# A change to a kernel

A Trainium2 kernel in raw Bass. Each change is traced through the code before it is run; then its result is given, and at the end why.

## The inputs

From the reference program:

~~~python
D_MODEL = 2048
BATCH = 1
SEQ = 512
DEPTH = 1
D_MIX = D_MODEL
D_RNN = D_MIX // 2
RNN_BLOCKS = 16
RNN_BLOCK = D_RNN // RNN_BLOCKS
CONV_WIDTH = 4
LRU_C = 8.0
MLA_HEADS = 8
QK_NOPE = 128
QK_ROPE = 64
V_HEAD = 128
D_ATT = MLA_HEADS * V_HEAD
Q_LORA = 512
KV_LORA = 512
ROPE_THETA = 10000.0
Q_BLOCK = 128
EPS = 1e-6
IN_SPLITS = (D_RNN, D_RNN, Q_LORA, KV_LORA, QK_ROPE, D_ATT)
D_IN = D_RNN + D_RNN + Q_LORA + KV_LORA + QK_ROPE + D_ATT
ADA_SCALE = 0.5
PLE_DIM = 256
A_HEADS = 16
A_KV_GROUPS = 4
A_REP = A_HEADS // A_KV_GROUPS
HEAD_DIM = 64
A_WIDTH = A_HEADS * HEAD_DIM
A_KV_WIDTH = A_KV_GROUPS * HEAD_DIM
CMP_LEN = 32
CMP_STRIDE = 16
CMP_RATIO = CMP_LEN // CMP_STRIDE
SEL_BLOCK = 64
SEL_TOP_N = 16
WINDOW = 512
FORCE_BONUS = 1000.0
B_WIDTH = D_MODEL // 2
B_GROUPS = 8
B_GROUP_DIM = B_WIDTH // B_GROUPS
B_CHUNK = 128
N_BRANCHES = 2
NEG = -1e30
IN_WIDTH = int(sum(IN_SPLITS_2))
SPLIT_IDX = [int(c) for c in np.cumsum(IN_SPLITS_2)[:-1]]
def setup_inputs(seed=0):
    out = dict(first_inputs(seed))
    for name, value in second_inputs(seed + 1).items():
        if name != "x":
            out[name + "_2"] = value
    return out
def setup_inputs(seed=0):
    import zlib
    import numpy as np
    out = dict(_drawn_inputs(seed))
    spreads = {}
    factors = {'b_ada': 5.397,
     'conv_b': 8.0,
     'b_rg_a': 64.0,
     'b_rg_x': 58.193,
     'q_a_norm': 8.0,
     'w_uq': 3.67,
     'kv_a_norm': 8.0,
     'q_norm_nope': 8.0,
     'q_norm_rope': 8.0,
     'k_norm_nope': 8.0,
     'k_norm_rope': 8.0,
     'norm_g_2': 2.845,
     'cmp_pe_k_2': 8.0,
     'cmp_w1_k_2': 4.585,
     'cmp_w2_k_2': 4.825,
     'cmp_pe_v_2': 28.473,
     'ln_v_g_2': 8.0,
     'ln_v_b_2': 32.836,
     'sgu_b_2': 6.259}
    for name, (base, spread) in spreads.items():
        noise = np.random.default_rng([zlib.crc32(name.encode()), seed]).standard_normal(out[name].shape)
        drawn = base * np.exp(spread * noise) if base else spread * noise
        out[name] = __import__('jax').numpy.asarray(drawn.astype(out[name].dtype))
    for name, factor in factors.items():
        out[name] = (out[name] * factor).astype(out[name].dtype)
    return out
~~~

## The kernel

This version passes the check below. Parts that the changes do not touch are left out, as marked.

~~~python
import numpy as np
import concourse.bass as bass
from concourse import mybir
from contextlib import ExitStack
F = mybir.dt.float32
R = mybir.dt.float32r
I32 = mybir.dt.int32
ALU = mybir.AluOpType
ACT = mybir.ActivationFunctionType
AX = mybir.AxisListType
P = 128
NT = 512
# ... lines 13 to 24 left out
for _n, _w in [("c", 16), ("b_ada", 48), ("conv_w", 32), ("conv_b", 8), ("b_rg_a", 8), ("b_rg_x", 8),
               ("lam", 8), ("q_a", 4), ("kv_a", 4), ("qnn", 1), ("qnr", 1), ("knn", 1), ("knr", 1),
               ("norm_g", 16), ("final_g", 16), ("pe_k", 32), ("pe_v", 32), ("invf", 1), ("sgn", 1)]:
# ... lines 28 to 56 left out
        at = out.index(("unit", 8 * m))
# ... lines 58 to 99 left out
    at = 0
# ... lines 101 to 141 left out
    place, before, landed, free = {}, {}, {}, [slot(c) for c in range(NPAIRED - 4, NPAIRED)]
# ... lines 143 to 146 left out
        before[key], had[k] = had.get(k), key
# ... lines 148 to 159 left out
    at, early = [[] for _ in PLAN], {}
# ... lines 161 to 207 left out
class Tally:
# ... lines 209 to 213 left out
    def up(self, sem, key, frees, by):
        self.count[sem] = self.count.get(sem, 0) + by
        if key:
            self.place[key] = (sem, self.count[sem])
        if frees is not None and not self.known:
            self.freed.setdefault(frees, []).append((sem, self.count[sem]))
# ... lines 220 to 222 left out
    def wait_ge(self, sem, v):
        if self.seen.get(sem, 0) < v:
            self.seen[sem] = v
            self.e.wait_ge(self.sems[sem], v)
# ... lines 227 to 246 left out
def build(nc, wst, xt, crow, pos, vec, cst, lrw, w2bd, selb, sgw, rows, pt, x1s, tgs, pls, out):
    ctx = ExitStack()
    with ctx:
        base = -(-nc.sbuf_base // 32) * 32
        made = [0]
        def at(kb, floats, dt=F, name=None):
# ... lines 253 to 266 left out
        def sub(t, i, width=NT):
            return t[:, i * width:(i + 1) * width]
        def half_of(t, i):
            return t[:, 256 * i:256 * i + 256]
        def V(name, i=0, n=1):
            a = VEC[name][0] + i
            return vt[:, a:a + n]
# ... lines 274 to 276 left out
        banks = [ctx.enter_context(nc.psum_tensor(f"bank{i}", [P, NT], F)) for i in range(3)]
# ... lines 278 to 280 left out
        banks.append(ctx.enter_context(nc.psum_tensor("bank7", [P, NT], F)))
# ... lines 282 to 307 left out
        one = area(50, 1, "one", F, P)
# ... lines 309 to 383 left out
        X2 = area(32, 16, "X2")
# ... lines 385 to 393 left out
        compact = [area(x, 1, f"O{x}", F, 4096) for x in (80, 64)]
        last_gate = {(14, 1): half_of(banks[4], 0), (15, 1): half_of(banks[5], 0), (14, 0): half_of(banks[0], 0),
                     (15, 0): half_of(banks[7], 1)}
        PL = [area(x, 1, f"PL{x}") for x in (8, 10, 98)]
        sqc = [area(4 + 2 * i, 1, f"sqc{i}") for i in range(2)]
# ... lines 399 to 411 left out
        SRC = {"m": {"b11": quadrant(MG, 0, 0), "b12": quadrant(MG, 0, 1), "t1": quadrant(MG, 0, 1), "b21": quadrant(MG, 1, 0),
                     "b22": quadrant(MG, 1, 1), "t2": tiles_of(TM2), "t3": tiles_of(TM3),
                     "t4": tiles_of(TM4)},
               "x2": {"b11": quadrant(X2, 0, 0), "b12": quadrant(X2, 0, 1), "t1": tiles_of(TX1), "b21": quadrant(X2, 1, 0),
                      "b22": quadrant(X2, 1, 1), "t2": tiles_of(TX2), "t3": tiles_of(TX3)}}
# ... lines 417 to 436 left out
        for n in (["vec", "cst", "pos", "selb", "lrw", "rows", "sgw", "w2bd", "pt", "x1s", "out"]
# ... lines 438 to 445 left out
                  + ["term_dve", "ada_dve", "mod_dve", "norm_dve", "lo_dve", "rot_dve", "smax_dve", "soft_dve",
                     "pt_dve", "lru_dve", "gate_dve", "res_dve", "cmp_dve", "ln_dve", "sgu_dve", "mg_dve", "out_dve"]
# ... lines 448 to 450 left out
        def up(sem, *key, frees=None, by=1):
            T.up(sem, key, frees, by)
            return S[sem], by
        def done(*key):
            return T.place[key] if T.known else T.place.get(key, ("vec", 0))
# ... lines 456 to 460 left out
        def claim(b, *key):
# ... lines 462 to 464 left out
            return banks[b], T.freed.get(before, []) if T.known and before is not None else []
# ... lines 466 to 480 left out
        def tensor(e):
# ... lines 482 to 484 left out
            def tick():
                for g in list(jobs):
                    if next(g, jobs) is jobs:
# ... lines 488 to 530 left out
            def led(name, st):
                to = [claim(ring("main"), "proj", name, n) for n in range(2)]
                for h in range(2):
                    for n, (o, prior) in enumerate(to):
# ... lines 535 to 653 left out
            def norm_batch(blocks, rope, key):
# ... lines 655 to 666 left out
                def spread(some):
                    to = [claim(ring("side"), "nbc", key, b) for b in some]
                    w.wait_ge(*done("nrs", key))
                    w.wait_ge("selb", 16)
                    for o, prior in to:
                        for f in prior:
                            w.wait_ge(*f)
                    for b, (o, prior) in zip(some, to):
# ... lines 675 to 807 left out
            def recurrence(c):
                yield
                to = [claim(ring("side"), "lru", c, j) for j in range(2)]
                w.wait_ge(*done("conv", c))
                w.wait_ge("lrw", 16 * (c + 1))
                for o, prior in to:
                    for f in prior:
                        w.wait_ge(*f)
                for j, (o, prior) in enumerate(to):
# ... lines 817 to 1057 left out
            def pair_product(name, p, part, st, between=None):
# ... lines 1059 to 1068 left out
                elif part == "a22" and last:
                    o, prior = claim(7, "pw", name, p)
                    w.wait_ge(*done("x3", 13))
# ... lines 1072 to 1095 left out
            def whole_pair(name, st):
                to = {"1": claim(7, "pu", name, 0), "2": claim(2, "pv", name, 0)}
                for part in FIRST_PARTS:
                    c, hi, lo = chunk(name, 0, part)
                    w.wait_ge(*done("whi", c))
                    o, prior = to[part[1]]
# ... lines 1102 to 1123 left out
            def last_sum(t):
# ... lines 1125 to 1127 left out
                w.wait_ge(*done("x3ss", 13))
                w.wait_ge(*done("x3sq", 14, t))
                for i in range(2):
                    for n, src in enumerate((ssc, sqc[0], sqc[1])):
                        if n == 2:
                            w.wait_ge(*done("x3sq", 15, t))
                        m = e.matmul(o[:, i:i + 1], sub(src, 2 * t + i, P), C("ones")[:, 0:1], start=n == 0, stop=n == 2)
                m.then_inc(*up("stat_pe", "x3sum", t))
            def last_spread(t):
                to = [claim((1, 2, 4, 5)[2 * t + a], "x3row", t, a) for a in range(2)]
                w.wait_ge(*done("rbc", t))
                for a, (o, prior) in enumerate(to):
# ... lines 1140 to 1151 left out
        def scalar(e):
# ... lines 1153 to 1155 left out
            def tick():
                for g in list(jobs):
                    if next(g, jobs) is jobs:
                        jobs.remove(g)
            def halves(cs):
                for c in cs:
# ... lines 1162 to 1167 left out
                    if PAIR_BEFORE[c] is not None:
# ... lines 1169 to 1187 left out
            e.activation(sm104, V("c", 0, 16), ACT.Tanh, scale=0.5).then_inc(*up("term_act", "ctanh"))
# ... lines 1189 to 1216 left out
            def small_terms(step):
                s0, s1, s2, s3 = sp_
                if step == 1:
                    e.activation(s0, V("lam", 0, 8), ACT.Abs).then_inc(*up("term_act"))
# ... lines 1221 to 1330 left out
            def norm_batch(rope, key, n):
# ... lines 1332 to 1334 left out
                if NRI_BEFORE[key] is None:
# ... lines 1336 to 1342 left out
            def head(name, n, dst, key, b, before):
# ... lines 1344 to 1349 left out
                if prev is None:
# ... lines 1351 to 1401 left out
            def unit_copy(u, before, PTx, guard):
# ... lines 1403 to 1405 left out
                if before is not None:
# ... lines 1407 to 1423 left out
            def recurrence(c):
                y = sub(YR, c)
                yield
                for j, (g_, hb) in enumerate(((g1, hba), (g2, hbx))):
                    for hd in range(2):
                        at, to = slice(64 * (hd ^ j), 64 * (hd ^ j) + 64), slice(64 * hd, 64 * hd + 64)
# ... lines 1430 to 1433 left out
                        e.activation(g_[to, :], bank("lru", c, hd)[at, :], ACT.Tanh, scale=0.5,
                                     bias=hb[to, c:c + 1]).then_inc(
# ... lines 1436 to 1487 left out
            def weighted(k):
                w.wait_ge(*done("res", "wout1", k))
                w.wait_ge(*done("used", INDEX["wout1", 15, k // 8]))
                e.activation(HT[k][0], sub(X1, k), ACT.Identity, scale=V("norm_g", k)).then_inc(
# ... lines 1492 to 1571 left out
            def attention2():
# ... lines 1573 to 1588 left out
                def copies(u, before):
                    for gb in range(2):
                        w.wait_ge(*done("tr", u, gb, 0))
                        if before is not None:
# ... lines 1593 to 1740 left out
            def tile_free(n):
                if n >= 6:
                    w.wait_ge(*done("x3", n - 4))
# ... lines 1744 to 1751 left out
            def kept_product(p, part):
                src_, n, s = {"a11": ("px", 2 * p, 0), "s1": ("py", 2 * p + 1, 1), "s2": ("px", 2 * p, 1)}[part]
                dst = half_of(tgt[n % 4], s)
# ... lines 1755 to 1757 left out
            def gate_tanh(n):
                if n < 2:
                    w.wait_ge(*done("used", INDEX["pleg", 0, ("a12", "a22")[n]]))
                    if n:
                        w.wait_ge(*done("x3", 0))
# ... lines 1763 to 1767 left out
                w.wait_ge(*done("x3", n - 1))
                e.activation(gate[:, :], tgt[n % 4][:, :], ACT.Tanh, scale=0.5).then_inc(*up("tanh_act", "pg", n))
            def kept_third(p):
                w.wait_ge(*done("prod", "pleg", p, "s3", 1))
                tile_free(2 * p + 1)
                e.activation(half_of(tgt[(2 * p + 1) % 4], 0), bank("px", "pleg", p)[:, 0:256], ACT.Copy).then_inc(
                    *up("prod_act", "prod", "pleg", p, "s3", frees=("px", "pleg", p)))
            def squared(n):
                w.wait_ge(*done("x3", n))
                if n >= 2:
                    w.wait_ge(*done("x3ss", n - 2))
                else:
                    for k in range(8):
                        w.wait_ge(*done("slo", "x2", "t1", k))
                        w.wait_ge(*done("diff", "x2", "t2", k))
                e.activation(sqc[n % 2][:, :], sub(X2, n), ACT.Square).then_inc(*up("sq_act", "x3sq", n))
                if n < SCALED:
                    w.wait_ge(*done("x3sq", n))
                    e.activation(sub(X2, n), sub(X2, n), ACT.Identity, scale=V("final_g", n)).then_inc(
                        *up("out_act", "x3g", n))
            for p in range(8):
                for g, part in enumerate(parts("pleg", p)):
                    if 0 < p < 7 and g == 6:
                        kept_third(p)
                    use()
                    if p == 0 and g == 3:
                        gate_tanh(0)
                    if p == 1 and g == 0:
                        gate_tanh(1)
                    if p == 0:
                        for o, a, b in {0: [("b21", 7, 8), ("b22", 7, 8), ("t2", 7, 8), ("t3", 0, 8)],
                                        1: [("t4", 0, 5), ("t4", 5, 8)], 2: [("t1", 0, 8)]}.get(g, ()):
                            residual(o, a, b)
                        continue
                    if g == 0:
                        if p > 1:
                            gate_tanh(2 * p - 1)
                        squared(2 * p - 2)
                    if part in ("a11", "s1", "s2"):
                        kept_product(p, part)
                    if g == 2:
                        squared(2 * p - 1)
                    if p < 7:
                        if g == 5:
                            gate_tanh(2 * p)
            spare = sm[:, 244:245]
            def last_tanh(n, t):
                w.wait_ge(*done("prod", "pleg", 7, ("s4" if t else "a12") if n == 14 else ("s3" if t else "a22")))
                if n == 14 or t:
                    for part in ("s3", "s4"):
                        w.wait_ge(*done("whi", INDEX["pleg", 7, part]))
                        w.wait_ge(*done("wlo", INDEX["pleg", 7, part]))
                    w.wait_ge(*done("prod", "pleg", 7, "s3" if n == 15 or t == 0 else "s4"))
                e.activation(last_gate[n, t], half_of(tgt[n % 4], t), ACT.Tanh, scale=0.5).then_inc(
                    *up("tanh_act", "pg", n, t))
            def last_square(n, t):
                w.wait_ge(*done("x3", n, t))
                w.wait_ge(*done("x3ss", n - 2))
                e.activation(half_of(sqc[n % 2], t), half_of(sub(X2, n), t), ACT.Square).then_inc(
                    *up("sq_act", "x3sq", n, t))
            def other_table(f):
                w.wait_ge(*now("root_act"))
                e.activation(spare, epsc, f).then_inc(*up("root_act"))
            def last_root(t):
                w.wait_ge(*done("x3sum", t))
                e.activation(rcol[:, 2 * t:2 * t + 2], bank("x3sum", t)[:, 0:2], ACT.Sqrt, scale=1.0 / 2048,
                             bias=epsc).then_inc(*up("root_act", "x3root", t, frees=("x3sum", t)))
            def last_rows(t):
                w.wait_ge(*done("x3row", t, 1))
                e.activation(half_of(rsc, t), bank("x3row", t, 1)[:, 0:256], ACT.Copy).then_inc(
                    *up("out_act", "rsc", t, frees=("x3row", t, 1)))
            last_tanh(14, 1)
            last_square(14, 1)
            last_tanh(15, 1)
            last_square(15, 1)
            other_table(ACT.Sqrt)
            last_root(1)
            other_table(ACT.Tanh)
            last_rows(1)
            last_tanh(14, 0)
# ... lines 1848 to 1853 stand in the diff
                store_half(e, w, 0, n, k)
            assert turn["use"] == len(PLAN)
        def vector(e):
            w = Waits(e, S)
            jobs = []
            def tick():
                for g in list(jobs):
                    if next(g, jobs) is jobs:
                        jobs.remove(g)
            def lower(k, src, st, before):
                w.wait_ge(*done("hhi", st, k))
                for a in before:
                    w.wait_ge(*a)
                e.tensor_tensor(HT[k][1], src, HT[k][0].bitcast(F), ALU.subtract).then_inc(*up("lo_dve", "hlo", st, k))
            e.memset(one[0:1, :], 1.0).then_inc(*up("term_dve", "one"))
            e.memset(epsc, EPS).then_inc(*up("term_dve"))
            e.memset(halfc, 0.5).then_inc(*up("term_dve", "halfc"))
            e.memset(tinyc, 1.3e-35).then_inc(*up("term_dve", "eps"))
            w.wait_ge(*done("ctanh"))
            e.scalar_tensor_tensor(cact, sm104, 1.0, V("c", 0, 16), ALU.add, ALU.mult).then_inc(*up("term_dve"))
            w.wait_ge(*now("term_dve"))
            e.tensor_scalar(cact, cact, 0.5, None, ALU.mult, ALU.bypass).then_inc(*up("term_dve", "cact"))
            w.wait_ge(*done("cact"))
            e.tensor_copy(c32[:, :].rearrange("p (k r) -> p k r", r=32),
                          cact.rearrange("p (k o) -> p k o", o=1).to_broadcast([P, 16, 32])).then_inc(
                *up("term_dve", "c32"))
            def e_lower(i):
                w.wait_ge(*done("hhi", "p", i))
                e.tensor_tensor(HT[14 + i][1], sub(PR, i), HT[14 + i][0].bitcast(F), ALU.subtract).then_inc(
                    *up("lo_dve", "hlo", "p", i))
            def ada_sums(g, j, dst, first, free, last):
                c = INDEX["ada", g, j]
                w.wait_ge(f"raw{slot(c)}", loaded(c))
                w.wait_ge(*done("cact"))
                for kk in range(2):
                    src = slots[slot(c)][:, kk * 512:kk * 512 + 512]
                    cc = cact[:, 2 * j + kk:2 * j + kk + 1]
                    if first and kk == 0:
                        for a in free:
                            w.wait_ge(*a)
                        e.tensor_scalar(dst, src, cc, None, ALU.mult, ALU.bypass).then_inc(*up("ada_dve"))
                    else:
                        w.wait_ge(*now("ada_dve"))
                        e.scalar_tensor_tensor(dst, src, cc, dst, ALU.mult, ALU.add).then_inc(
                            *up("ada_dve", "adadve", c, kk))
                if last:
                    T.place["adaacc", g] = T.place["adadve", c, 1]
            def ada_bias(g, o, frees):
                cols = modc[:, 4 * g:4 * g + 4]
                e.tensor_tensor(cols, o, V("b_ada", 4 * g, 4), ALU.add).then_inc(*up("mod_dve", "mod", g, frees=frees))
            def c_rows(i):
                w.wait_ge(*done("cBt", i))
                e.scalar_tensor_tensor(sub(cB, i), sub(junk, i % 2), 1.0, bank("crow", i)[:, :], ALU.add, ALU.mult).then_inc(
                    *up("term_dve", "cB", i, frees=("crow", i)))
            def scales(g, j):
                c = INDEX["adt", g, j]
                f, i = 2 * g + j // 2, j % 2
                w.wait_ge(f"raw{slot(c)}", loaded(c))
                w.wait_ge(*done("cB", 3))
                w.wait_ge(*done("bsc"))
                w.wait_ge(*now("ada_dve"))
                e.tensor_tensor_reduce(
                    out=junk[:, :], in0=slots[slot(c)], in1=cB[:, 1024 * i:1024 * (i + 1)], scale=0.5,
                    scalar=half[:, 0:1] if i else bsc[:, f:f + 1], op0=ALU.mult, op1=ALU.add,
                    accum_out=modc[:, 16 + f:17 + f] if i else half[:, 0:1]).then_inc(*up("ada_dve", "adt", c))
            def rooted_x(ks):
                for k in ks:
                    w.wait_ge(*done("rsx"))
                    w.wait_ge(f"x{k // 4}", 16)
                    w.wait_ge(*done("xsq", k))
                    e.tensor_tensor(sub(X0, k), sub(X0, k), rsx[:, :], ALU.mult).then_inc(*up("mod_dve", "xr", k))
            def shifts(g):
                w.wait_ge(*done("adacol", g))
                w.wait_ge("vec", 16)
                e.tensor_tensor(modc[:, 2 * g:2 * g + 2], bank("adacol", g)[:, 0:2], V("b_ada", 2 * g, 2), ALU.add).then_inc(
                    *up("mod_dve", "shift", g, frees=("adacol", g)))
            def h_lowers(g):
                for k in range(2 * g, 2 * g + 2):
                    w.wait_ge(*done("hhi", "h", k))
                    w.wait_ge(*done("h", k))
# ... lines 1934 to 1941 left out
            def decay_terms(late):
                L = V("lam", 0, 8)
# ... lines 1944 to 1962 left out
                step(hba, V("b_rg_a", 0, 8), 0.5, None, ALU.mult)
                step(hbx, V("b_rg_x", 0, 8), 0.5, None, ALU.mult, ALU.bypass, "terms")
            def angles():
# ... lines 1966 to 1968 left out
                step(PF[:, :], PF[:, :], V("invf"), None, ALU.mult)
# ... lines 1970 to 1993 left out
            e.tensor_scalar(bsc, V("b_ada", 16, 16), 1.0, None, ALU.add, ALU.bypass).then_inc(*up("term_dve", "bsc"))
# ... lines 1995 to 2003 left out
            def weight_lowers(cs):
                for c in cs:
                    w.wait_ge(*done("whi", c))
                    w.wait_ge(f"raw{slot(c)}", loaded(c))
                    if PAIR_BEFORE[c] is not None:
# ... lines 2009 to 2012 left out
            for item in OPENING:
# ... lines 2014 to 2016 left out
                if item[0] == "adt":
# ... lines 2018 to 2020 left out
                    if (g, j) == (0, 3):
                        w.wait_ge(*done("xroot"))
                        e.reciprocal(rsx[:, :], rsx[:, :]).then_inc(*up("norm_dve", "rsx"))
# ... lines 2024 to 2043 left out
            step(SIN[:, :], SIN[:, :], V("sgn"), None, ALU.mult)
# ... lines 2045 to 2053 left out
            def latent_norm(which, gain, hi, lo, st):
                w.wait_ge(*done("latroot", which))
                e.reciprocal(rsa[which][:, :], rsa[which][:, :]).then_inc(*up("norm_dve", "rsa", which))
                yield
                for i in range(4):
# ... lines 2059 to 2068 left out
                    e.scalar_tensor_tensor(una[i][:, :], sub(LR, 4 * which + i), V(gain, i), rsa[which][:, :], ALU.mult,
                                           ALU.mult).then_inc(*up("norm_dve", "una", which, i))
# ... lines 2071 to 2081 left out
            def norm_batch(blocks, rope, key):
# ... lines 2083 to 2085 left out
                e.reciprocal(rs, rs).then_inc(*up("norm_dve", "nrs", key))
# ... lines 2087 to 2089 left out
                def scaled_rope(b):
# ... lines 2091 to 2095 left out
                    if XN_BEFORE[key, b] is None:
# ... lines 2097 to 2103 left out
                    e.scalar_tensor_tensor(xn, dst, gain, o[:, :], ALU.mult, ALU.mult).then_inc(
                        *up("norm_dve", "nxn", key, b, frees=("nbc", key, b)))
                for b, (dst, gain) in enumerate(blocks):
                    if not rope:
# ... lines 2108 to 2110 left out
                        e.scalar_tensor_tensor(dst, dst, gain, o[:, :], ALU.mult, ALU.mult).then_inc(
                            *up("norm_dve", "head", key, b, frees=("nbc", key, b)))
# ... lines 2113 to 2128 left out
            def heads_of(tiles, i0, gain):
                return [(sub(tiles, i0 + b), V(gain)) for b in range(4)]
            jobs.append(norm_batch([(KR[:, :], V("knr"))], True, "kr"))
# ... lines 2132 to 2144 left out
            def unit_softmax(u, Sx, scale, table, gate, guard):
                mx, nb, rs, ri = smx[:, 0:4], smx[:, 4:8], smx[:, 8:12], smx[:, 12:16]
                before = unit["u"]
                for i in (3, 2, 0, 1):
# ... lines 2149 to 2153 left out
                    if before is not None:
# ... lines 2155 to 2166 left out
                if gate is not None:
# ... lines 2168 to 2176 left out
            def unit_copies(u, before, PTx, guard):
                for j in (1, 2, 3):
# ... lines 2179 to 2183 left out
                    if before is not None:
# ... lines 2185 to 2200 left out
            def recurrence(c):
                y = sub(YR, c)
                cw = [V("conv_w", 8 * j + c) for j in range(4)]
# ... lines 2204 to 2208 left out
                e.tensor_scalar(xc[:, :], o[:, :], cw[3], V("conv_b", c), ALU.mult, ALU.add).then_inc(*up("lru_dve"))
# ... lines 2210 to 2284 left out
            def weighted(k):
# ... lines 2286 to 2288 left out
                e.scalar_tensor_tensor(HT[k][1], sub(X1, k), V("norm_g", k), HT[k][0].bitcast(F), ALU.mult,
# ... lines 2290 to 2306 left out
            e.reciprocal(rsb[:, :], rsb[:, :]).then_inc(*up("norm_dve", "rsb"))
            def rooted(i):
                w.wait_ge(*done("proj", "w2f", i))
                w.wait_ge(*done("rsb"))
                e.tensor_tensor(sub(KC, i + i // 2).rearrange("p (r m) -> p m r", m=32),
                                bank("proj", "w2f", i)[:, :].rearrange("p (m r) -> p m r", r=16),
                                rsb[:, :].rearrange("p (m r) -> p m r", r=16), ALU.mult).then_inc(
                    *up("norm_dve", "kc", i, frees=("proj", "w2f", i)))
            for k in range(16):
# ... lines 2316 to 2320 left out
                e.scalar_tensor_tensor(unb[k][:, :], sub(X1, k), V("norm_g", k), rsb[:, :], ALU.mult,
                                       ALU.mult).then_inc(*up("norm_dve", "unb", k))
# ... lines 2323 to 2401 left out
            def attention2():
# ... lines 2403 to 2408 left out
                def softmax(u, before, t, gate):
                    for gb, i in PAIR_ORDER:
# ... lines 2411 to 2418 left out
                        if before is not None:
# ... lines 2420 to 2440 left out
                def copies(u, before):
                    for j in (1, 2, 3):
                        for gb in range(2):
# ... lines 2444 to 2451 left out
                            if before is not None:
# ... lines 2453 to 2551 left out
            def diff(st, o, a, b):
                raws = MG if st == "m" else X2
# ... lines 2554 to 2667 left out
                    diff("m", "t3", k, k + 1)
                    diff("m", "t2", k, k + 1)
                    diff("m", "t4", k, k + 1)
                elif i % 4 == 0 and i:
                    prep_lo("m", "t2", k, k + 1)
                    prep_lo("m", "t3", k, k + 1)
                if i >= 29:
                    for a in ((0, 2), (4, 6), ())[i - 29]:
                        lower_tiles(a, a + 2, 0)
            for a in range(8, 16, 2):
                lower_tiles(a, a + 2, 1)
            prep_lo("m", "t2", 7, 8)
            prep_lo("m", "t3", 7, 8)
            weight_sum("wout2", 1, "s1")
            diff("m", "t1", 0, 8)
            weight_sum("wout2", 1, "s2")
            def quarter(n, s):
                return half_of(sub(X2, n), s)
            def residual(p, part):
                n0, n1 = blocks_of("wout2", p)
                w.wait_ge(*done("used", INDEX["wout2", p, part]))
                to = {"a11": [(n0, 0)], "s1": [(n1, 1)], "a12": [(n0, 0)], "s2": [(n0, 1)], "s4": [(n0, 1)],
                      "s3": [(n1, 1), (n1, 0)], "a22": [(n1, 0)]}[part]
                of = {"a11": "px", "s1": "py", "a12": "pz", "s2": "px", "s4": "py", "s3": "px", "a22": "pz"}[part]
                before = {"a12": "a11", "s4": "s2", "s3": "s1", "a22": "s3"}.get(part)
                if before:
                    w.wait_ge(*done("prod", "wout2", p, before))
                for n, s in to:
                    if n < 8:
                        w.wait_ge(f"ax{n}", 96 + 16)
                    else:
                        w.wait_ge(f"bx{n - 8}", 16)
                    frees = (of, "wout2", p) if part in ("s4", "a22") or part == "s3" and s == 0 else None
                    e.tensor_tensor(quarter(n, s), bank(of, "wout2", p)[:, 0:256], quarter(n, s), ALU.add).then_inc(
                        *up("prod_dve", "prod", "wout2", p, part, frees=frees))
            def whole_residual(n):
                k = n // 8
                w.wait_ge(*done("used", INDEX["wout2", 0, ("a12", "a22")[k]]))
                w.wait_ge(*(("ax0", 96 + 16), ("bx0", 16))[k])
                e.tensor_tensor(sub(X2, n), bank(("pu", "pv")[k], "wout2", 0)[:, :], sub(X2, n), ALU.add).then_inc(
                    *up("prod_dve", "prod", "wout2", 0, ("s4", "a22")[k], frees=(("pu", "pv")[k], "wout2", 0)))
                T.place["prod", "wout2", 0, ("a12", "s3")[k]] = T.place["prod", "wout2", 0, ("s4", "a22")[k]]
            def next_of(name, p):
                return (name, p + 1) if p < 7 else None
            whole_residual(0)
            prep_lo("m", "t1", 0, 8)
            sum_lo("wout2", 1, "s1")
            weight_sum("wout2", 1, "s3")
            whole_residual(8)
            for p in range(1, 8):
                for g, part in enumerate(PARTS):
                    residual(p, part)
                    to = next_of("wout2", p)
                    if g == 0:
                        sum_lo("wout2", p, "s2")
                        weight_sum("wout2", p, "s4")
                    elif g == 1:
                        sum_lo("wout2", p, "s4")
                        if p == 7:
                            prep_lo("x2", "b11", 0, 7)
                    elif g == 2:
                        sum_lo("wout2", p, "s3")
                        if p == 7:
                            prep_lo("x2", "b12", 0, 7)
                    elif g == 3:
                        if to:
                            weight_sum(*to, "s1")
                        else:
                            prep_lo("x2", "b21", 0, 7)
                    elif g == 4:
                        if to:
                            weight_sum(*to, "s2")
                    elif g == 5:
                        if p == 7:
                            prep_lo("x2", "b11", 7, 8)
                            prep_lo("x2", "b12", 7, 8)
                            continue
                        for o in ("t1", "t2", "t3"):
                            diff("x2", o, 0 if p == 1 else p, p + 1)
                        sum_lo(*to, "s1")
                    elif to:
                        diff("x2", "t4", 0 if p == 1 else p, p + 1)
                        weight_sum(*to, "s3")
            def gated(g, x, m, n, *t):
                w.wait_ge(*done("pg", n, *t))
                w.wait_ge(f"pl{n % 3}", 16 * (n // 3 + 1))
                e.scalar_tensor_tensor(g, g, 1.0, m, ALU.add, ALU.mult).then_inc(*up("out_dve"))
                w.wait_ge(*now("out_dve"))
                for o in ("b21", "b22") if n >= 8 else ("b11", "b12"):
                    w.wait_ge(*done("shi", "x2", o, n % 8))
                    w.wait_ge(*done("slo", "x2", o, n % 8))
                for o in ("t1", "t2", "t3", "t4"):
                    w.wait_ge(*done("diff", "x2", o, n % 8))
                e.scalar_tensor_tensor(x, g, 0.5, x, ALU.mult, ALU.add).then_inc(*up("out_dve", "x3", n, *t))
            def whole_gated(n):
                gated(gate[:, :], sub(X2, n), PL[n % 3][:, :], n)
            def last_gated(n, t):
                gated(last_gate[n, t], half_of(sub(X2, n), t), half_of(PL[n % 3], t), n, t)
            def last_root(t):
                r = rcol[:, 2 * t:2 * t + 2]
                w.wait_ge(*done("x3root", t))
                e.reciprocal(r, r).then_inc(*up("norm_dve"))
                w.wait_ge(*now("norm_dve"))
                for k in range(8):
                    w.wait_ge(*done("shi", "x2", "t3", k))
# ... lines 2773 to 2783 stand in the diff
                    w.wait_ge(*(done("x3", n, t) if n > 13 else done("x3", n)))
                    w.wait_ge(*(done("x3sq", n, t) if n > 13 else done("x3sq", n)))
                    w.wait_ge(*done("used", INDEX["pleg", 7, "s2" if t else "s3"]))
                    if n < SCALED:
                        w.wait_ge(*done("x3g", n))
                        e.tensor_tensor(compact[t][:, 256 * n:256 * n + 256], quarter(n, t),
                                        bank("x3row", t, 0)[:, 0:256], ALU.mult).then_inc(*up("out_dve", "out", n, t))
                        continue
                    e.scalar_tensor_tensor(compact[t][:, 256 * n:256 * n + 256], quarter(n, t), V("final_g", n),
                                           bank("x3row", t, 0)[:, 0:256], ALU.mult, ALU.mult).then_inc(
                        *up("out_dve", "out", n, t))
            def gate_product(p, part):
                of, n, s = {"a12": ("pz", 2 * p, 0), "s4": ("py", 2 * p, 1), "s3": ("px", 2 * p + 1, 1),
                            "a22": ("pw" if p == 7 else "pz", 2 * p + 1, 0)}[part]
                before = {"a12": "a11", "s4": "s2", "s3": "s1", "a22": "s3"}[part]
                w.wait_ge(*done("used", INDEX["pleg", p, part]))
                w.wait_ge(*done("prod", "pleg", p, before))
                o = bank(of, "pleg", p)[:, 0:256]
                g = half_of(tgt[n % 4], s)
                if part == "s3":
                    e.tensor_tensor(g, o, g, ALU.add).then_inc(*up("prod_dve", "prod", "pleg", p, "s3", 1))
                    if p == 7:
                        w.wait_ge(*done("x3", 11))
                        e.tensor_copy(half_of(tgt[n % 4], 0), o).then_inc(
                            *up("prod_dve", "prod", "pleg", p, "s3", frees=(of, "pleg", p)))
                else:
                    frees = (of, "pleg", p) if part != "a12" or p == 7 else None
                    e.tensor_tensor(g, o, g, ALU.add).then_inc(*up("prod_dve", "prod", "pleg", p, part, frees=frees))
            prep_lo("x2", "b22", 0, 7)
            prep_lo("x2", "b21", 7, 8)
            prep_lo("x2", "b22", 7, 8)
            for o in ("t1", "t2", "t3", "t4"):
                diff("x2", o, 7, 8)
            weight_sum("pleg", 1, "s1")
            weight_sum("pleg", 1, "s2")
            prep_lo("x2", "t2", 0, 8)
            prep_lo("x2", "t1", 0, 8)
            sum_lo("pleg", 1, "s1")
            whole_gated(0)
            weight_sum("pleg", 1, "s3")
            for p in range(1, 7):
                for g, part in enumerate(PARTS):
                    if g not in (0, 1, 3):
                        gate_product(p, part)
                    to = next_of("pleg", p)
                    if g == 0:
                        sum_lo("pleg", p, "s2")
                        weight_sum("pleg", p, "s4")
                        whole_gated(2 * p - 1)
                    elif g == 1:
                        sum_lo("pleg", p, "s4")
                    elif g == 2:
                        sum_lo("pleg", p, "s3")
                    elif g == 3:
                        weight_sum(*to, "s1")
                    elif g == 4:
                        weight_sum(*to, "s2")
                    elif g == 5:
                        sum_lo(*to, "s1")
                        whole_gated(2 * p)
                    else:
                        weight_sum(*to, "s3")
            sum_lo("pleg", 7, "s2")
            weight_sum("pleg", 7, "s4")
            whole_gated(13)
            sum_lo("pleg", 7, "s4")
            sum_lo("pleg", 7, "s3")
            gate_product(7, "s4")
            last_gated(14, 1)
            gate_product(7, "s3")
            last_gated(15, 1)
            gate_product(7, "a12")
            last_root(1)
            outputs(1, range(8, 10))
            last_gated(14, 0)
# ... lines 2859 to 2868 stand in the diff
            turn = {"use": 0}
            def halves(cs):
                for c in cs:
                    if 2 <= c < NSTART:
                        continue
                    if PLAN[c][0] in PAIRED:
                        if PLAN[c][2][0] == "a":
                            w.wait_ge(*done("whi", c))
                            raw_there(w, c)
                            w.wait_ge(*done("used", PAIR_BEFORE[c]))
                            e.tensor_tensor(lo_of(c), raw_of(c), hi_of(c).bitcast(F), ALU.subtract).then_inc(
                                *up("wlo_pool", "wlo", c))
                        continue
                    w.wait_ge(*done("whi", c))
                    w.wait_ge(f"raw{slot(c)}", loaded(c))
                    if PAIR_BEFORE[c] is not None:
                        w.wait_ge(*done("used", PAIR_BEFORE[c]))
                    if PLAN[c][0] == "w2g":
                        e.tensor_tensor(WG[:, :, 48:96], slots[slot(c)][:, 0:768].rearrange("p (k n) -> p k n", k=16),
                                        WG[:, :, 0:48].bitcast(F), ALU.subtract).then_inc(*up("wlo_pool", "wlo", c))
                        continue
                    e.tensor_tensor(lo_of(c), slots[slot(c)], hi_of(c).bitcast(F),
                                    ALU.subtract).then_inc(*up("wlo_pool", "wlo", c))
            def use(n=1):
                for _ in range(n):
                    halves(SPLIT_AT[turn["use"]])
                    turn["use"] += 1
            def lower(k, src, st, before):
                w.wait_ge(*done("hhi", st, k))
                for a in before:
                    w.wait_ge(*a)
                e.tensor_tensor(HT[k][1], src, HT[k][0].bitcast(F), ALU.subtract).then_inc(*up("lo_pool", "hlo", st, k))
            use(2)
            for i in range(8):
                w.wait_ge(*done("xsq", 2 * i))
                w.wait_ge(*done("xsq", 2 * i + 1))
                e.tensor_tensor(sqs[i][:, :], sqs[i][:, :], sqt[i % 4][:, :], ALU.add).then_inc(
                    *up("ssum_pool", "xpair", i))
            use(NSTART - 2)
            def latent_pair(i):
                w.wait_ge(*done("latsq", i))
                w.wait_ge(*done("latsq", i + 1))
                e.tensor_tensor(sqa[i][:, :], sqa[i][:, :], sqa[i + 1][:, :], ALU.add).then_inc(
                    *up("ssum_pool", "latpair", i))
            latent_pair(0)
            latent_pair(2)
            halves(SPLIT_EARLY[turn["use"]])
            latent_pair(4)
            def latent(which, hi, lo, st):
                for i in (0, 2):
                    w.wait_ge(*done("una", which, i))
                    w.wait_ge(*done("hhi", st, i))
                    e.tensor_tensor(sub(lo, i), una[i][:, :], sub(hi, i).bitcast(F), ALU.subtract).then_inc(
                        *up("lo_pool", "hlo", st, i))
            use()
            latent(0, qnh, qnl, "q")
            use(3)
            latent_pair(6)
            use(1)
            use(1)
            latent(1, kvh, kvl, "kv")
            use(INDEX["ukvv", 3, 0] + 1 - turn["use"])
            use(INDEX["wout1", 0, 0] - turn["use"])
            for n in range(16):
                use({0: 3, 1: 1}.get(n, 2))
                w.wait_ge(*done("x1sq", n))
                if n == 0:
                    first_done(w)
                    e.tensor_copy(ssb[:, :], sqb[0][:, :]).then_inc(*up("ssum_pool", "x1ss", 0))
                elif n < 15:
                    w.wait_ge(*now("ssum_pool"))
                    e.tensor_tensor(ssb[:, :], ssb[:, :], sqb[n % 2][:, :], ALU.add).then_inc(
                        *up("ssum_pool", "x1ss", n))
            halves(SPLIT_EARLY[turn["use"]])
            use(4)
            w.wait_ge(*done("rsb"))
            e.memset(KCT[:, :], 0.0).then_inc(*up("fill_pool"))
            e.memset(PCT[:, :], 0.0).then_inc(*up("fill_pool"))
            e.memset(VCC[:, :], 0.0).then_inc(*up("fill_pool", "blank"))
            for kv, pe_ in enumerate(("pe_k", "pe_v")):
# ... lines 2949 to 2951 left out
                e.tensor_copy(x.rearrange("p (r m) -> p m r", m=32)[:, 0:2, :],
                              V(pe_, 0, 32).rearrange("p (q r) -> p q r", r=16)).then_inc(*up("fill_pool", "pe", kv))
# ... lines 2954 to 2966 left out
            def squares(n):
                w.wait_ge(*done("x3sq", n))
                if n == 0:
# ... lines 2970 to 2973 left out
                    e.tensor_copy(ssc[:, :], sqc[0][:, :]).then_inc(*up("ssum_pool", "x3ss", 0))
                else:
                    w.wait_ge(*now("ssum_pool"))
                    e.tensor_tensor(ssc[:, :], ssc[:, :], sqc[n % 2][:, :], ALU.add).then_inc(
                        *up("ssum_pool", "x3ss", n))
# ... lines 2979 to 2995 left out
            for t in (1, 0):
                for n in range(POOLED[t]):
# ... lines 2998 to 3000 left out
                    e.tensor_tensor(compact[t][:, 256 * n:256 * n + 256], half_of(sub(X2, n), t), half_of(rsc, t),
                                    ALU.mult).then_inc(*up("out_pool", "out", n, t))
            assert turn["use"] == len(PLAN)
        def sync(e):
            w = Waits(e, S)
            turn = {"ld": 0}
            def load(upto):
                while turn["ld"] <= upto:
# ... lines 3009 to 3013 left out
                    if b is not None and b[0] in PAIRED:
# ... lines 3015 to 3019 left out
                    elif b is not None:
# ... lines 3021 to 3126 left out
            def earlier(n):
# ... lines 3128 to 3131 left out
                e.dma_start(sub(X2, n), x1s[n]).then_inc(*up(f"ax{n}" if n < 8 else f"bx{n - 8}", by=16))
# ... lines 3133 to 3140 left out
            def embedded_again(n):
                w.wait_ge("pls", 256)
                if n >= 3:
                    w.wait_ge(*done("x3", n - 3))
# ... lines 3145 to 3151 left out
                e.dma_start(PL[n % 3][:, :], pls[n]).then_inc(*up(f"pl{n % 3}", by=16))
# ... lines 3153 to 3165 left out
        def store_half(e, w, t, n, k):
            for i in range(n, n + k):
                w.wait_ge(*done("out", i, t))
            e.dma_start(out[t, :, 256 * n:256 * (n + k)], compact[t][:, 256 * n:256 * (n + k)]).then_inc(
# ... lines 3170 to 3194 left out
        for program in (tensor, scalar, vector, gpsimd, sync):
            T.start(False) if program is tensor else None
# ... lines 3197 to 3310 left out
def kernel(**inputs):
# ... lines 3312 to 3331 left out
    put("final_g", _cols(i["final_g_2"], 16))
# ... lines 3333 to 3371 left out
~~~

## The check

Each version is built for the chip and then run in the instruction-level simulator with its race detector on. The run must end, and the outputs must be finite and agree with the reference within bounds. A version can fail by a data race, a semaphore race, a deadlock, NaN or inf, wrong values, a read of memory that it has not written, or a refusal by the build. The simulator fills memory that was never written with NaN and refuses most reads of bytes that still belong to an earlier tile. The race detector takes semaphore waits and drains, with what follows from them, as order. Queue order serves between TensorE's matmuls and transposes, except in the row-tile case below; on another engine it does not order a compute instruction's write after an earlier compute instruction's read, whatever the distance. It also counts as data races, when nothing orders them, two engines on one PSUM bank and 32-partition quadrant, reads included; two matmuls from different row tiles of one tiling mode into one bank and quadrant; and two Pool instructions in which different Q7 cores both read or both write the same 16 partitions, the cores being counted from each operand's start partition. A wait on an engine's compute instruction covers its earlier compute instructions. Most reads of SBUF or PSUM bytes last written under another tensor's name are refused, padding included.

## Change 1, to the kernel above

~~~diff
--- before.py
+++ after.py
@@ -1848,6 +1848,7 @@
             last_square(14, 0)
             last_tanh(15, 0)
             other_table(ACT.Sqrt)
+            last_square(15, 0)
             last_root(0)
             last_rows(0)
             for n, k in ((5, 2), (0, 2), (7, 2), (9, 2), (2, 3), (11, 2), (13, 3)):
@@ -2773,11 +2774,6 @@
                     w.wait_ge(*done("slo", "x2", "t3", k))
                 e.tensor_copy(half_of(rbc, t).rearrange("p (i r) -> p i r", r=P),
                               r.unsqueeze(2).to_broadcast([P, 2, P])).then_inc(*up("norm_dve", "rbc", t))
-            def last_square():
-                w.wait_ge(*done("x3", 15, 0))
-                w.wait_ge(*done("x3ss", 13))
-                x = half_of(sub(X2, 15), 0)
-                e.tensor_tensor(half_of(sqc[1], 0), x, x, ALU.mult).then_inc(*up("norm_dve", "x3sq", 15, 0))
             def outputs(t, ns):
                 for n in ns:
                     w.wait_ge(*done("x3row", t, 0))
@@ -2859,10 +2855,9 @@
             gate_product(7, "a22")
             outputs(1, range(10, 11))
             last_gated(15, 0)
-            last_square()
-            outputs(1, range(11, 13))
+            outputs(1, range(11, 14))
             last_root(0)
-            outputs(1, range(13, 16))
+            outputs(1, range(14, 16))
             outputs(0, range(5, 16))
         def gpsimd(e):
             w = Waits(e, S)
~~~

### Trace

1. Hunk by hunk:
 - Scalar tail: `last_square(15, 0)` is added between `other_table(ACT.Sqrt)` and `last_root(0)`. It reads X2 tile 15 half 0, writes `sqc[1]` half 0 and increments `sq_act`.
 - Vector: the local `last_square()` is deleted (same bytes, semaphore `norm_dve`, key `("x3sq", 15, 0)`).
 - Vector tail: its call goes; `outputs(1, ...)` splits as 11..13 and 14..15 around `last_root(0)`, where it was 11..12 and 13..15.

2. Names. The scalar program already defines `last_square(n, t)` and calls it for (14,1), (15,1), (14,0). The vector definition and its only printed call go together. Key `x3sq 15 0` now has exactly one producer, via `*up("sq_act", "x3sq", n, t)`, so `done("x3sq", 15, 0)` resolves to (sq_act, count). `sq_act` rises on ScalarE alone in the printed lines, and (15,0) comes after (14,0).

3. The removed block's waits were `done("x3", 15, 0)` and `done("x3ss", 13)`. With n=15 the scalar version waits for `done("x3", n, t)` = x3 15 0 and `done("x3ss", n - 2)` = x3ss 13: the same pair. If an earlier wait in that program already reached x3ss 13, Waits may skip it, harmlessly.

4. Could the write to `sqc[1]` half 0 hit an earlier access? `squared(13)` wrote all of `sqc[1]`; Pool `squares(13)` reads it after x3sq 13, then raises x3ss 13, which ScalarE waits for. So both that read and the previous write precede the new one. `last_square(15, 1)` wrote columns 256..511, and `last_sum(1)` reads `sub(src, 2*t+i, P)` = blocks 2 and 3, the same columns. The new write is columns 0..255. Disjoint.

5. Is the read of X2 tile 15 half 0 ordered after its writer? `gated` ends with `up("out_dve", "x3", n, *t)` on the add that writes x; ScalarE waits for that value. Later readers, `outputs(0, ...)`, write only `compact[0]`. No later write to X2 is printed.

6. Does the consumer still wait? TensorE in `last_sum(0)`: x3ss 13, x3sq 14 0, then before n == 2 `done("x3sq", 15, t)`. Blocks 0 and 1 of `sqc[1]` are read only then. The old `norm_dve` wait also covered earlier VectorE work; does losing it matter? The new square itself waited for x3 15 0 on `out_dve`, so the gate reads in banks 0 and 7 are still behind TensorE. The bank claim of `x3sum` is in omitted lines (1125–1127), but its first matmuls start under unchanged waits.

7. Can a cycle form? ScalarE: tanh(15,0) → table → square(15,0) → last_root(0). VectorE `last_gated(15, 0)` needs pg 15 0, issued before the square. Then `outputs(1, 11..13)`, then VectorE `last_root(0)` needs x3root 0 ← ScalarE root ← x3sum 0 ← square(15,0) ← x3 15 0. That chain only runs backwards. `outputs(1, 13)` needs x3row 1 0, x3 13, x3sq 13 and used pleg 7 s2; the first and last were already needed by `outputs(1, 8)`, and x3 13 came from `whole_gated(13)`. x3sq 13 is from `squared(13)`, in the p=7, g=2 trip, long before the tail. No loop.

8. PSUM. The new activation touches SBUF only. `outputs(1, 13)` reads bank 4 (x3row 1 0). `last_spread(0)` takes banks 1 and 2 and needs rbc 0, so it starts after this read. Beside `last_sum(0)`, bank 4 was already being read by outputs 11 and 12 at that point, and the claim's frees do not change: bank 4 shows none in `outputs`. `compact[1]` columns 3328..3583 are written once, by the same engine.

9. Neighbours on ScalarE. `other_table` writes `spare`, after `now("root_act")`; the square touches neither `spare` nor `rcol`. Is Square safe after a Sqrt table call? The Trainium skill's activation-table page says a missing function gives wrong results without a fault, but that the compiler back end puts a load before every activation needing one. At worst a reload, costing time. Operands are fp32 SBUF to SBUF, [128, 256], the form already used for (15,1).

10. Remaining waits. VectorE `outputs(0, 15)` waits for x3sq 15 0, now on `sq_act`; `last_root(0)` orders its reciprocal and copy through `now("norm_dve")`, recounted without the deleted increment. The value x·x is unchanged within fp32 tolerance.

11. Forecast: no fault is found. The riskiest new access is the ScalarE write of `sqc[1]` half 0 against Pool's read for n=13, closed by `w.wait_ge(*done("x3ss", n - 2))`; the read of X2 is closed by `w.wait_ge(*done("x3", n, t))`. A pass is expected, with omitted claim lines the main doubt.

Verdict before the run: it passes the check (chance of passing: 95 in 100).

### Result

The version passed the check. It also gave the right result on a Trainium2 chip.

## Why change 1 passed

A near version was refused by the build:

~~~text
AssertionError: tensor_tensor: in0 and in1 cannot both be in PSUM; an instruction reads at most one non-scalar input from PSUM (copy one to SBUF first)
  line 3212, in build: @block.vector
  line 3214, in _: vector(e)
  line 2865, in vector: last_square()
  line 2782, in last_square: e.tensor_tensor(half_of(sqc[1], 0), x, x, ALU.mult).then_inc(*up("norm_dve", "x3sq", 15, 0))
~~~

From that version to this one (the hunks that bear on the fault; 2 others are left out):

~~~diff
--- before.py
+++ after.py
@@ -1849,4 +1849,5 @@
             last_tanh(15, 0)
             other_table(ACT.Sqrt)
+            last_square(15, 0)
             last_root(0)
             last_rows(0)
@@ -2759,11 +2760,9 @@
                 for o in ("t1", "t2", "t3", "t4"):
                     w.wait_ge(*done("diff", "x2", o, n % 8))
-                e.scalar_tensor_tensor(x if to is None else to, g, 0.5, x, ALU.mult, ALU.add).then_inc(
-                    *up("out_dve", "x3", n, *t))
+                e.scalar_tensor_tensor(x, g, 0.5, x, ALU.mult, ALU.add).then_inc(*up("out_dve", "x3", n, *t))
             def whole_gated(n):
                 gated(gate[:, :], sub(X2, n), PL[n % 3][:, :], n)
             def last_gated(n, t):
-                gated(last_gate[n, t], half_of(sub(X2, n), t), half_of(PL[n % 3], t), n, t,
-                      to=last_gate[15, 0] if (n, t) == (15, 0) else None)
+                gated(last_gate[n, t], half_of(sub(X2, n), t), half_of(PL[n % 3], t), n, t)
             def last_root(t):
                 r = rcol[:, 2 * t:2 * t + 2]
@@ -2776,9 +2775,4 @@
                 e.tensor_copy(half_of(rbc, t).rearrange("p (i r) -> p i r", r=P),
                               r.unsqueeze(2).to_broadcast([P, 2, P])).then_inc(*up("norm_dve", "rbc", t))
-            def last_square():
-                w.wait_ge(*done("x3", 15, 0))
-                w.wait_ge(*done("x3ss", 13))
-                x = last_gate[15, 0]
-                e.tensor_tensor(half_of(sqc[1], 0), x, x, ALU.mult).then_inc(*up("norm_dve", "x3sq", 15, 0))
             def outputs(t, ns):
                 for n in ns:
@@ -2792,6 +2786,5 @@
                                         bank("x3row", t, 0)[:, 0:256], ALU.mult).then_inc(*up("out_dve", "out", n, t))
                         continue
-                    e.scalar_tensor_tensor(compact[t][:, 256 * n:256 * n + 256],
-                                           last_gate[15, 0] if (n, t) == (15, 0) else quarter(n, t), V("final_g", n),
+                    e.scalar_tensor_tensor(compact[t][:, 256 * n:256 * n + 256], quarter(n, t), V("final_g", n),
                                            bank("x3row", t, 0)[:, 0:256], ALU.mult, ALU.mult).then_inc(
                         *up("out_dve", "out", n, t))
~~~

The version holds because the moved square reads SBUF and keeps both of its waits. ScalarE's `last_square(15, 0)` squares `half_of(sub(X2, n), t)` into `half_of(sqc[n % 2], t)`. `w.wait_ge(*done("x3", n, t))` puts it after the add that writes that half. `w.wait_ge(*done("x3ss", n - 2))` puts it after Pool's read of `sqc[1]` for n = 13. TensorE meets the sole producer's count through `w.wait_ge(*done("x3sq", 15, t))`, and nothing VectorE does before `last_gated(15, 0)` needs that square.

The near version sent the last x3 half to `last_gate[15, 0]`, which is `half_of(banks[7], 1)`, in PSUM. Its `last_square()` then passed `x = last_gate[15, 0]` as both inputs of one VectorE `tensor_tensor`; the message names exactly that line. The rule comes from the message and the Trainium skill's PSUM page: a VectorE instruction takes at most one tensor input from PSUM.

Here the add writes `x` in X2 again and the square is a one-input activation. `outputs` pairs `quarter(n, t)` from SBUF with `bank("x3row", t, 0)` as its single PSUM input. The near version's `outputs` line for (15, 0) also took two PSUM inputs; a refusal there is likely, not run.

The trace in hindsight. Steps 3 to 6 decided it: the pair of waits is unchanged, columns 0..255 of `sqc[1]` are apart from 256..511, and the consumer's key follows the new producer. Step 9 closes the operand question with "fp32 SBUF to SBUF". Recounts agree: bank 4 from `(1, 2, 4, 5)[2 * t + a]` at t = 1, a = 0; columns 3328..3583 for n = 13.

Step 6 left the `x3sum` claim open because its lines are left out; the pass settles it for the checker. Step 7 leaves out `x3g`, as `SCALED` is not printed; its only printed producer is `squared`, whose n = 13 call precedes the tail anyway. Step 9's table doubt is settled on the chip by the right result there.

To carry over. When an elementwise operation moves between VectorE and ScalarE, check which memory each tensor input lies in, since VectorE takes at most one from PSUM, and check that the old waits and the completion key move with it.
